# A change to a kernel

A Trainium2 kernel in Tile. Each change is traced through the code before it is run; then its result is given, and at the end why.

## The inputs

From the reference program:

~~~python
D_MODEL = 1024
BATCH = 1
SEQ = 1024
DEPTH = 1
DEC_BATCH = 8
DEC_SEQ = 16
PAST_LEN = 1024
CHUNK = 64
Q_BLOCK = 128
HG_HEADS = 4
HG_DK = 128
HG_DV = 128
MLA_HEADS = 4
MLA_NOPE = 128
MLA_ROPE = 64
MLA_V = 128
Q_LORA = 384
KV_LORA = 256
ROPE_THETA = 10000.0
MLA_SCALE = (MLA_NOPE + MLA_ROPE) ** -0.5
MIX_WIDTH = HG_HEADS * HG_DV + MLA_HEADS * MLA_V
IN_WIDTH = 2 * HG_HEADS * HG_DK + 2 * HG_HEADS * HG_DV + Q_LORA + KV_LORA + MLA_ROPE
D_FF = 2816
CONV_W = 3
EPS = 1e-6
kernel_name = 'hymba_hgrn2_mla_convglu_adaln_stream_step'
_drawn_inputs = setup_inputs
def setup_inputs(seed: int = 0) -> dict:
    key = jax.random.key(seed)
    ks = jax.random.split(key, 26)
    D = D_MODEL
    L = DEPTH
    def nrm(k, shape, scale):
        return jax.random.normal(k, shape, jnp.float32) * scale
    return {
        'x_prompt': nrm(ks[0], (BATCH, SEQ, D), 1.0),
        'x_sample': nrm(ks[1], (DEC_BATCH, DEC_SEQ, D), 1.0),
        'c_prompt': nrm(ks[2], (BATCH, D), 1.0),
        'c_sample': nrm(ks[3], (DEC_BATCH, D), 1.0),
        'cache_kv_latent': nrm(ks[4], (L, DEC_BATCH, PAST_LEN, KV_LORA), 1.0),
        'cache_k_rope': nrm(ks[5], (L, DEC_BATCH, PAST_LEN, MLA_ROPE), 1.0),
        'state_hgrn': nrm(ks[6], (L, DEC_BATCH, HG_HEADS, HG_DK, HG_DV), 0.5),
        'state_ffn_conv': nrm(ks[7], (L, DEC_BATCH, CONV_W - 1, D_FF), 1.0),
        'w_ada': nrm(ks[8], (L, D, 6 * D), 0.5 * D ** -0.5),
        'b_ada': nrm(ks[9], (L, 6 * D), 0.01),
        'norm_mix_gain': 1.0 + nrm(ks[10], (L, D), 0.02),
        'w_in': nrm(ks[11], (L, D, IN_WIDTH), D ** -0.5),
        'hg_lb_logits': nrm(ks[12], (L + 1, HG_HEADS * HG_DK), 0.1),
        'hg_norm_gain': 1.0 + nrm(ks[13], (L, HG_DV), 0.02),
        'mla_q_norm_gain': 1.0 + nrm(ks[14], (L, Q_LORA), 0.02),
        'mla_kv_norm_gain': 1.0 + nrm(ks[15], (L, KV_LORA), 0.02),
        'w_uq': nrm(ks[16], (L, Q_LORA, MLA_HEADS * (MLA_NOPE + MLA_ROPE)), Q_LORA ** -0.5),
        'w_uk': nrm(ks[17], (L, KV_LORA, MLA_HEADS, MLA_NOPE), KV_LORA ** -0.5),
        'w_uv': nrm(ks[18], (L, KV_LORA, MLA_HEADS, MLA_V), KV_LORA ** -0.5),
        'w_out': nrm(ks[19], (L, MIX_WIDTH, D), MIX_WIDTH ** -0.5),
        'norm_ffn_gain': 1.0 + nrm(ks[20], (L, D), 0.02),
        'w_up': nrm(ks[21], (L, D, 2 * D_FF), D ** -0.5),
        'conv_w': nrm(ks[22], (L, CONV_W, D_FF), CONV_W ** -0.5),
        'conv_b': nrm(ks[23], (L, D_FF), 0.01),
        'w_down': nrm(ks[24], (L, D_FF, D), D_FF ** -0.5),
        'final_norm_gain': 1.0 + nrm(ks[25], (D,), 0.02),
    }
def setup_inputs(seed=0):
    import zlib
    import numpy as np
    out = dict(_drawn_inputs(seed))
    spreads = {}
    factors = {'cache_kv_latent': 5.074,
     'cache_k_rope': 8.0,
     'norm_mix_gain': 2.996,
     'hg_norm_gain': 8.0,
     'mla_q_norm_gain': 8.0,
     'mla_kv_norm_gain': 3.011,
     'w_uq': 2.827,
     'w_uk': 3.138,
     'norm_ffn_gain': 8.876,
     'conv_b': 37.322,
     'final_norm_gain': 7.757}
    for name, (base, spread) in spreads.items():
        noise = np.random.default_rng([zlib.crc32(name.encode()), seed]).standard_normal(out[name].shape)
        drawn = base * np.exp(spread * noise) if base else spread * noise
        out[name] = __import__('jax').numpy.asarray(drawn.astype(out[name].dtype))
    for name, factor in factors.items():
        out[name] = (out[name] * factor).astype(out[name].dtype)
    return out
~~~

## The kernel

This version passes the check below. Parts that the changes do not touch are left out, as marked.

~~~python
import math
from contextlib import ExitStack
from itertools import chain
import numpy as np
import concourse.bacc as bacc
import concourse.bass as bass
import concourse.tile as tile
from concourse import mybir
from concourse.bass_utils import run_bass_kernel_spmd
F32 = mybir.dt.float32
F32R = mybir.dt.float32r
U8 = mybir.dt.uint8
AF = mybir.ActivationFunctionType
ALU = mybir.AluOpType
AX = mybir.AxisListType
P = 128
DM = 1024
SEQ = 1024
NB = 8
DS = 16
NSMP = NB * DS
T = SEQ + NSMP
PAST = 1024
HH = 4
QL = 384
KVL = 256
ROPE = 64
DFF = 2816
NFF = DFF // P
EPS = 1e-6
SCALE = (128 + 64) ** -0.5
HSCALE = 128 ** -0.5
KT = DM // P
TG = 384
NTG = 3
NT = T // P
HALF = T // 4
EXT = 2 + SEQ + NB * (DS + 2)
CV = EXT - 2
NEG = -3.0e38
SH1, SC1, G1, SH2, SC2, G2 = range(6)
ADA_BLOCKS = (
    [((SC1, i), (SH1, i)) for i in range(8)]
    + [((G1, 2 * i), (G1, 2 * i + 1)) for i in range(4)]
    + [((SC2, i), (SH2, i)) for i in range(8)]
    + [((G2, 2 * i), (G2, 2 * i + 1)) for i in range(4)]
)
V_BADA = 0
V_GMIX = 48
V_GFFN = 56
V_GFIN = 64
V_QG = 72
V_KVG = 75
V_HGG = 77
V_LB = 78
V_CW = 86
V_CB = 152
NV = 174
FB11, FB22, FB21, FT1, FT2, FT3, FT4 = range(7)
LEVELS = (0, 1, 2, 4, 8, 16)
def _masks():
    m = np.zeros((P, len(LEVELS), 32), np.float32)
    s = np.arange(P) % 32
    t = np.arange(32)
    for i, h in enumerate(LEVELS):
        if h == 0:
            ok = s[:, None] == t[None, :]
        else:
            ok = (
                (s[:, None] // (2 * h) == t[None, :] // (2 * h))
                & ((s[:, None] // h) % 2 == 0)
                & ((t[None, :] // h) % 2 == 1)
            )
        m[:, i] = ok
    return m
def _rope_tables():
    half = ROPE // 2
    inv = (10000.0 ** (-np.arange(half) / half)).astype(np.float32)
    pos = np.concatenate([np.arange(SEQ), np.tile(PAST + np.arange(DS), NB)]).astype(np.float32)
    ang = (pos[None, :] * inv[:, None]).astype(np.float32)
    cos = np.cos(ang.astype(np.float64)).astype(np.float32)
    sin = np.sin(ang.astype(np.float64)).astype(np.float32)
    return np.tile(cos, (4, 1)), np.concatenate([-sin, sin, -sin, sin], 0)
def layout(i):
    f = np.float32
    g = {k: np.asarray(v) for k, v in i.items()}
    c = np.ascontiguousarray
    x = np.concatenate([g["x_prompt"].reshape(SEQ, DM), g["x_sample"].reshape(NSMP, DM)], 0)
    r = {"x": c(x.T.reshape(KT, P, T))}
    cc = np.zeros((32, DM), f)
# ... lines 91 to 98 left out
    def unit(a):
        return a.reshape(a.shape[0] // P, P, a.shape[1]).transpose(1, 0, 2)
    def cols(a, o, n=P):
        return unit(a[:, o:o + n])
# ... lines 103 to 128 left out
    def ch(a):
        return a.reshape(-1, P).T
# ... lines 131 to 146 left out
OUTS = {
# ... lines 148 to 172 left out
class Layer:
    def __init__(self, tc, I, O, ctx):
        self.tc, self.nc, self.I, self.O = tc, tc.nc, I, O
        e = ctx.enter_context
        self.cp = e(tc.tile_pool(name="cp", bufs=1))
        self.pp = e(tc.tile_pool(name="pp", bufs=1, space=bass.MemoryType.PSUM))
        self.dp = e(tc.tile_pool(name="dp", bufs=1, space=bass.MemoryType.DRAM))
        self.wp = e(tc.tile_pool(name="wp", bufs=1))
        self.up = e(tc.tile_pool(name="up", bufs=1))
        self.n = 0
        self.slabs = {}
        self.bg, self.slow = [], []
    def name(self, s):
        self.n += 1
        return f"{s}{self.n}"
    def u(self, shape=(P, T), dt=F32, s="u"):
        return self.up.tile(list(shape), dt, tag="u", bufs=24, name=self.name(s))
    def b(self, shape=(P, T), dt=F32, s="b"):
        return self.up.tile(list(shape), dt, tag="b", bufs=12, name=self.name(s))
    def s(self, shape, dt=F32):
        return self.up.tile(list(shape), dt, tag="s", bufs=6, name=self.name("s"))
    def t(self, n=1, k="t"):
        return self.up.tile([P, n], F32, tag="t", bufs=12, name=self.name(k))
    def ps(self, tag="mm"):
        return self.pp.tile([P, 512], F32, tag=tag, bufs=4, name=self.name(tag))
    def w(self, shape, dt=F32):
        return self.wp.tile(list(shape), dt, tag="w", bufs=7, name=self.name("w"))
    def slab(self, kind, i, dt):
        if (kind, i, dt) not in self.slabs:
            self.slabs.pop((kind, i, F32 if dt == F32R else F32R), None)
            n = self.name(kind)
            if kind == "W":
                t = self.wp.tile([P, DM], dt, tag="w", bufs=7, name=n)
            else:
                t = self.up.tile([P, T if kind == "U" else EXT], dt, tag=kind.lower(), bufs=24 if kind == "U" else 12, name=n)
            self.slabs[kind, i, dt] = t
        return self.slabs[kind, i, dt]
    def U(self, i, n=T):
        return self.slab("U", i, F32R)[:, :n]
    def B(self, i, n=T, dt=F32):
        return self.slab("B", i, dt)[:, :n]
    def W(self, i, dt=F32R, n=DM):
        return self.slab("W", i, dt)[:, :n]
    def const(self, shape, dt=F32):
        return self.cp.tile(list(shape), dt, name=self.name("c"))
    def step(self, n):
        for _ in range(n):
            self.advance(self.bg)
        for _ in range(2):
            self.advance(self.slow)
    def advance(self, gens):
        for g in list(gens):
            if next(g, self) is self:
                gens.remove(g)
    def drain(self, gens=None):
        while gens or (gens is None and self.bg):
            self.advance(gens or self.bg)
    def wload(self, src, shape, eng=None, new=None):
        nc = self.nc
        w = new or self.w
        raw, hi, lo = w(shape), w(shape, F32R), w(shape, F32R)
# ... lines 234 to 242 left out
        return hi, lo
    def split(self, hi, lo, raw):
        self.nc.scalar.copy(hi, raw)
        self.nc.vector.tensor_sub(lo, raw, hi.bitcast(F32))
    def mm3(self, out, w, x, start, stop):
        mm = self.nc.tensor.matmul
        mm(out, lhsT=w[0], rhs=x[0], start=start, stop=False)
        mm(out, lhsT=w[0], rhs=x[1], start=False, stop=False)
        mm(out, lhsT=w[1], rhs=x[0], start=False, stop=stop)
    def rstd(self, r, v, l):
        nc = self.nc
        nc.scalar.activation(l, v, AF.Ln)
        nc.scalar.activation(r, l, AF.Exp, scale=-0.5)
        nc.vector.tensor_mul(l, r, r)
        nc.vector.scalar_tensor_tensor(l, v, -0.5, l, op0=ALU.mult, op1=ALU.mult)
        nc.vector.scalar_tensor_tensor(r, l, 1.5, r, op0=ALU.add, op1=ALU.mult)
    def ms(self, v, sq, n, tag="bg"):
        nc = self.nc
        w = sq.shape[-1]
        for o in range(0, w, 512):
            m = min(512, w - o)
            p = self.ps(tag)
            nc.tensor.matmul(p[:, :m], lhsT=self.ones, rhs=sq[:, o:o + m], start=True, stop=True)
            nc.vector.tensor_scalar(v[:, o:o + m], p[:, :m], 1.0 / n, EPS, op0=ALU.mult, op1=ALU.add)
    def explog(self):
        self.tc.keep_in_program_order(self.nc.scalar.preload_act_table_set("natural_log_exp_and_others"))
    def constants(self):
        nc, I = self.nc, self.I
        self.vec = self.const([P, NV])
        cst = self.const([P, 2 * P + 24])
        self.ident, self.ones = cst[:, :P], cst[:, P:2 * P]
        self.sel, self.of4, self.of2 = cst[:, 2 * P:2 * P + 18], cst[:, 2 * P + 18:2 * P + 22], cst[:, 2 * P + 22:]
        self.msk = self.const([P, len(LEVELS), 32], U8)
        self.mod = self.const([P, 6, KT, 9])
# ... lines 277 to 284 left out
        self.xs = [self.b(s="x") for _ in range(KT)]
# ... lines 286 to 290 left out
    def prepare(self):
        nc, I = self.nc, self.I
# ... lines 293 to 300 left out
        V = self.vec
# ... lines 302 to 316 left out
    def masks(self):
        mf = self.s([P, len(LEVELS), 32])
        self.nc.sync.dma_start(mf, self.I["msk"])
        self.nc.vector.tensor_copy(self.msk, mf)
    def ada_load(self, b, new=None):
        w = [(new or self.u)([P, 4, 256], s="wa") for _ in range(2)]
        for i in range(2):
            self.nc.sync.dma_start(w[i], self.I["w_ada"][b, :, 4 * i:4 * i + 4])
        return w
    def ada_mm(self, part, sc, w, first, last):
        for half in range(2):
            for j in range(4):
                self.nc.tensor.matmul(
                    part[32 * j:32 * j + 32, :256], lhsT=sc[:, 4 * half + j], rhs=w[half][:, j],
                    start=first and half == 0, stop=last and half == 1, tile_position=(0, 32 * j),
                )
    def ada_out(self, part, bs):
        nc = self.nc
        n = len(bs)
# ... lines 336 to 338 left out
        res = self.ps("bg")
# ... lines 340 to 352 left out
    def ada(self, b, w):
        part = self.ps("bg")
        self.ada_mm(part, self.sc[0], w, True, True)
        yield from self.ada_out(part, (b,))
    def ada_rest(self):
        for b in range(8, 24, 2):
            part = None
            for i in range(2):
                w = self.ada_load(b + i, self.b)
                yield
                part = part or self.ps("bg")
                self.ada_mm(part, self.sc[i], w, i == 0, i == 1)
            yield from self.ada_out(part, (b, b + 1))
    def smod(self, m, i):
        return self.mod[:, m, i, 1:9].unsqueeze(2).to_broadcast([P, NB, DS])
    def modulate(self, t, kt, sc, sh, lo, hi):
        nc = self.nc
        n = min(hi, SEQ) - lo
        if n > 0:
            nc.scalar.activation(t[:, :n], t[:, :n], AF.Identity, bias=self.mod[:, sh, kt, 0:1], scale=self.mod[:, sc, kt, 0:1])
        if hi > SEQ:
            v = t[:, n:].rearrange("p (b t) -> p b t", t=DS)
            nc.vector.tensor_mul(v, v, self.smod(sc, kt))
            nc.vector.tensor_add(v, v, self.smod(sh, kt))
    def front(self):
        nc, I = self.nc, self.I
        cs = [slice(TG * g, TG * g + TG) for g in range(NTG)]
        xs = self.xs
        h = self.h = [(self.u(dt=F32R, s="hh"), self.u(dt=F32R, s="hl")) for _ in range(KT)]
        r = {}
        def load(g):
            for kt in range(KT):
                nc.sync.dma_start(xs[kt][:, cs[g]], I["x"][kt, :, cs[g]])
        def weight(src, shape, new):
            raw, hi, lo = [f(shape, t) for f, t in zip(new, (F32, F32R, F32R))]
            nc.sync.dma_start(raw, src)
            def convert(eng, between=None):
                nc.scalar.copy(hi, raw)
                if between:
                    between()
                eng.tensor_sub(lo, raw, hi.bitcast(F32))
            return (hi, lo), convert
        def stats(g):
            c = cs[g]
            p = self.ps("bg")
# ... lines 398 to 416 left out
        def prep(kt, g):
            lo, hi = TG * g, min(TG * g + TG, SEQ)
            x, sc, sh = xs[kt], self.mod[:, SC1, kt, 0:1], self.mod[:, SH1, kt, 0:1]
            c = slice(lo, hi)
            nc.vector.scalar_tensor_tensor(x[:, c], x[:, c], sc, r[g][:, :hi - lo], op0=ALU.mult, op1=ALU.mult)
            nc.scalar.activation(h[kt][0][:, c], x[:, c], AF.Identity, bias=sh)
            nc.vector.scalar_tensor_tensor(h[kt][1][:, c], x[:, c], sh, h[kt][0][:, c].bitcast(F32), op0=ALU.add, op1=ALU.subtract)
            if hi < TG * g + TG:
                c = slice(SEQ, T)
                nc.vector.tensor_mul(x[:, c], x[:, c], r[g][:, hi - lo:])
                self.modulate(x[:, c], kt, SC1, SH1, SEQ, T)
                self.split(h[kt][0][:, c], h[kt][1][:, c], x[:, c])
        w, u = self.w, self.u
        W, wa = [], []
        banks = []
        def mult_u(i, kt, g, bank=None):
            w, b = W[i][0], bank or banks[i]
            self.mm3(b[:, :TG], (w[0][:, kt], w[1][:, kt]), (h[kt][0][:, cs[g]], h[kt][1][:, cs[g]]), kt == 0, kt == KT - 1)
        def mult_v(kt, j, bank):
            c = slice(P * j, P * j + P)
            w = W[3 + kt // 4][0]
            self.mm3(bank[:, :256], (h[kt][0][:, c], h[kt][1][:, c]), (w[0][:, kt % 4], w[1][:, kt % 4]), kt == 0, kt == KT - 1)
        def unit_w(j):
            W.append(weight(I["w_in"][j], [P, KT, P], (w, w, w)))
        def half_w(i, new):
            W.append(weight(I["w_hi"][0, :, 4 * i:4 * i + 4], [P, 4, 256], new))
# ... lines 443 to 458 left out
            banks += [self.ps("mm") for _ in range(4)] + [self.ps("bg") for _ in range(2)]
# ... lines 460 to 471 left out
                def us():
                    for i in range(2 if kt < 1 else 3):
                        for k in range(0 if i == 2 and kt == 1 else kt, kt + 1):
                            mult_u(i, k, 0)
                def vs_(n):
                    for k in range(0 if n == 2 else n, n + 1):
                        for j in range(3):
                            mult_v(k, j, banks[3 + j])
# ... lines 480 to 496 left out
        def out_u(i, g, bank):
            if i == 2:
                nc.scalar.mul(outs[i][:, cs[g]], bank[:, :TG], HSCALE)
            else:
                nc.scalar.copy(outs[i][:, cs[g]], bank[:, :TG])
        def out_v(j, bank):
            for i in range(2):
                nc.scalar.copy(vs[i][:, j], bank[:, P * i:P * i + P])
# ... lines 505 to 509 left out
            b = [self.ps("mm") for _ in range(3)]
# ... lines 511 to 523 left out
                p = self.ps("mm")
# ... lines 525 to 528 left out
    def fill(self):
        while self.queue and len(self.ahead) < 2:
            self.ahead.append(self.wload(*self.queue.pop(0)))
    def next_weight(self):
        self.fill()
        w = self.ahead.pop(0)
        self.fill()
        return w
    def unit(self, j, scale=None, steps=4, new=None):
        nc = self.nc
        w = self.next_weight()
# ... lines 540 to 551 left out
        return o
    def vpair(self, pr, steps=3):
        nc = self.nc
        ws = [self.next_weight() for _ in range(2)]
# ... lines 556 to 568 left out
    def hgrn(self, hd, hf, hg, hq, v):
        nc, I = self.nc, self.I
# ... lines 571 to 585 left out
        A = self.s([P, NT, 32])
        AF_ = self.b([P, NT, P], s="AF")
        nc.gpsimd.memset(AF_, 0.0)
        for li, h in enumerate(LEVELS + (32,)):
# ... lines 590 to 592 left out
            else:
                X = self.b(s="X")
                def vw(a, i):
                    return a[:, :ns].rearrange("p (n two h) -> p n two h", two=2, h=h)[:, :, i]
# ... lines 597 to 612 left out
            pb = self.ps("bg")
# ... lines 614 to 635 left out
        X = self.b([P, 8, 2, 64], s="X")
        def half(a, i):
            return a[:, :SEQ].rearrange("p (j c t) -> p j c t", c=2, t=64)[:, :, i]
# ... lines 639 to 649 left out
        pb = self.ps("bg")
# ... lines 651 to 661 left out
            pb = self.ps("bg")
# ... lines 663 to 666 left out
        S = self.b([P, 8, P], s="S")
        for o in range(0, 8, 4):
            pb = self.ps("bg")
# ... lines 670 to 683 left out
        pu = [self.ps("bg") for _ in range(2)]
# ... lines 685 to 691 left out
        pb = self.ps("bg")
# ... lines 693 to 699 left out
        ot, sq = self.b(s="ot"), self.b(s="sq")
# ... lines 701 to 703 left out
            pb = self.ps("bg")
# ... lines 705 to 720 left out
            p = self.ps("bg")[:, :TG]
# ... lines 722 to 729 left out
    def phase_b(self):
        self.mix = [self.dp.tile([P, T], F32, name=self.name("mix")) for _ in range(8)]
# ... lines 732 to 749 left out
        acc, sq = self.b(s="acc"), self.b(s="sq")
# ... lines 751 to 778 left out
    def latent_q(self, cq):
        yield from self.normed(cq, V_QG, QL)
        for t in cq:
            hi, lo = self.u(dt=F32R, s="cqh"), self.u(dt=F32R, s="cql")
            self.split(hi, lo, t)
            self.cqs.append((hi, lo))
            yield
    def latent_kv(self, lat):
        nc = self.nc
        yield from self.normed(lat, V_KVG, KVL)
        for j, t in enumerate(lat):
            nc.scalar.dma_start(self.O["lat_o"][j], t)
            hi, lo = self.b([P, SEQ], F32R, s="lh"), self.b([P, SEQ], F32R, s="ll")
            self.split(hi, lo, t[:, :SEQ])
            nc.gpsimd.tensor_copy(self.lat_s[:, j], t[:, SEQ:])
            self.lats.append((hi, lo))
            yield
    def rope_k(self, kp):
        nc = self.nc
        yield from self.rope(kp, self.b)
        nc.scalar.dma_start(self.O["kpe_o"], kp[:ROPE])
        self.kph, self.kpl = self.b([P, SEQ], F32R, s="kh"), self.b([P, SEQ], F32R, s="kl")
        self.split(self.kph, self.kpl, kp[:, :SEQ])
        nc.scalar.copy(self.kp_s, kp[:, SEQ:])
        yield
# ... lines 804 to 821 left out
        nc, I, V = self.nc, self.I, self.vec
# ... lines 823 to 832 left out
        lat.append(self.unit(15, steps=2, new=self.b))
        lat.append(self.unit(16, steps=2, new=self.b))
# ... lines 835 to 842 left out
        order = (4, 0, 1, 2, 3, 5)
# ... lines 844 to 886 left out
    def keys(self, pr):
        nc = self.nc
        K = []
# ... lines 890 to 901 left out
        V = []
# ... lines 903 to 917 left out
        for p, _ in pieces:
# ... lines 919 to 936 left out
        nc, mm = self.nc, self.nc.tensor.matmul
# ... lines 938 to 966 left out
            pb = self.ps("bg")
# ... lines 968 to 981 left out
        po = self.ps("bg")
# ... lines 983 to 994 left out
    def sample_mla(self):
        nc, I, mm = self.nc, self.I, self.nc.tensor.matmul
# ... lines 997 to 1000 left out
            p = self.ps("bg")
# ... lines 1002 to 1006 left out
        p = self.ps("bg")
# ... lines 1008 to 1010 left out
        for pr in range(NB // 2):
# ... lines 1012 to 1041 left out
            pb = self.ps("bg")
# ... lines 1043 to 1046 left out
                ps.append(self.ps("bg"))
# ... lines 1048 to 1068 left out
            PT = self.u([P, NT, P], s="PT")
            for o in range(0, NT, 4):
                m = min(4, NT - o)
                pb = self.ps("bg")
# ... lines 1073 to 1077 left out
            po = self.ps("bg")
# ... lines 1079 to 1085 left out
            pb = self.ps("bg")
# ... lines 1087 to 1094 left out
        pb = self.ps("bg")
# ... lines 1096 to 1103 left out
    def phase_c(self):
# ... lines 1105 to 1107 left out
        for pr in range(2):
            K, V = self.keys(pr)
# ... lines 1110 to 1123 left out
        self.values(soft[0], soft[1], self.weights_t(soft[1], soft[2]), soft[3])
    def sumsq(self, acc, x, first, eng=None):
        nc = self.nc
        eng = eng or nc.gpsimd
        if first:
            nc.scalar.activation(acc, x, AF.Square)
        else:
            sq = self.s([P, TG])
            nc.scalar.activation(sq, x, AF.Square)
            eng.tensor_add(acc, acc, sq)
    def out_weights(self):
        nc = self.nc
        while self.queue and not self.ahead:
            i = self.n_out % 2
            self.n_out += 1
            raw, hi, lo = [a.rearrange("p (k n) -> p k n", n=P) for a in (self.W(5 + i, F32), self.W(2 * i), self.W(2 * i + 1))]
            nc.sync.dma_start(raw, self.I["w_out"][self.queue.pop(0)])
            with self.tc.high_priority():
                nc.scalar.copy(hi, raw)
                nc.vector.tensor_sub(lo[:, :7], raw[:, :7], hi[:, :7].bitcast(F32))
                nc.gpsimd.tensor_sub(lo[:, 7:], raw[:, 7:], hi[:, 7:].bitcast(F32))
            self.ahead.append((hi, lo))
    def mixed(self, hf, ms):
        nc = self.nc
        n = 2 * HALF
        for k in range(0, KT, 2):
            raw, hi, lo = self.u([P, 2, n], s="mr"), self.u([P, 2, n], F32R, s="mh"), self.u([P, 2, n], F32R, s="ml")
            for i in range(2):
                nc.sync.dma_start(raw[:, i], self.mix[k + i][:, n * hf:n * hf + n])
            self.split(hi, lo, raw)
            ms += [(hi[:, i], lo[:, i]) for i in range(2)]
            yield
    def x2_slab(self, hf, k):
        if hf == 1 and k > 1:
            if k not in self.x2_more:
                self.x2_more[k] = self.u([P, 2, 2 * HALF], s="x2")
            return self.x2_more[k]
        return self.B((4, 6)[hf] + k).rearrange("p (two n) -> p two n", two=2)
    def proj_out(self, hf, ms, steps):
        nc = self.nc
        n = 2 * HALF
        base = n * hf
        st = self.B((10, 8)[hf]).rearrange("p (two n) -> p two n", two=2)
        acc, sq = st[:, 0], st[:, 1]
        self.x2_more, kept = {}, self.kept
        order = ((0, 1, 2, 3, 4, 5, 6, 7), (6, 7, 0, 1, 2, 3, 4, 5))[hf]
        for i, d in enumerate(order):
            x2 = self.x2_slab(hf, d % 4)[:, d // 4]
            nc.sync.dma_start(x2, self.I["x"][d, :, base:base + n])
            if hf and i < 2:
                w = kept[i]
            else:
                w = self.ahead.pop(0)
            if i < KT - 1 if hf == 0 else i:
                self.out_weights()
            self.kept = self.kept[-1:] + [w]
            for c in (slice(0, HALF), slice(HALF, n)):
                p = self.ps()
                for k in range(KT):
                    self.mm3(p[:, :HALF], (w[0][:, k], w[1][:, k]), [a[:, c] for a in ms[k]], k == 0, k == KT - 1)
                self.residual(x2[:, c], p, d, base + c.start, G1)
                self.step(steps)
            nc.scalar.dma_start(self.x2d[d][:, base:base + n], x2)
            nc.scalar.activation(sq if i else acc, x2, AF.Square)
            if i:
                nc.vector.tensor_add(acc, acc, sq)
        return acc
    def form_slabs(self, hf):
        if hf == 0:
            s = [self.U(i) for i in range(14)]
        else:
            s = [self.U(i) for i in range(14, 20)] + [self.B(i, T, F32R) for i in range(4, 8)] + [self.U(i) for i in range(20, 24)]
        s = [a.rearrange("p (k n) -> p k n", n=HALF) for a in s]
        order = (FB11, FB21, FB22, FT1, FT2, FT4, FT3)
        return {f: (s[2 * i], s[2 * i + 1]) for i, f in enumerate(order)}
    def norm2(self, hf, acc, forms):
        nc = self.nc
        n = 2 * HALF
        base = n * hf
        rv = self.B((11, 3)[hf]).rearrange("p (two n) -> p two n", two=2)
        r, v = rv[:, 0], rv[:, 1]
        for i in range(2):
            c = slice(HALF * i, HALF * i + HALF)
            p = self.ps("bg")[:, :HALF]
            nc.tensor.matmul(p, lhsT=self.ones, rhs=acc[:, c], start=True, stop=True)
            nc.vector.tensor_scalar(v[:, c], p, 1.0 / DM, EPS, op0=ALU.mult, op1=ALU.add)
        yield
        self.rstd(r, v, acc if hf == 0 else self.B(2, n))
        yield
        xs = [self.x2_slab(hf, k) for k in range(4)]
        forms.update(self.form_slabs(hf))
        if hf == 0:
            bs = [self.B(i).rearrange("p (k n) -> p k n", n=HALF) for i in range(4)]
        else:
            bs = [self.B(2).rearrange("p (k n) -> p k n", n=HALF)] + [self.u([P, 4, HALF], s="nb") for _ in range(3)]
        b12, b11, b22, b21 = bs
        for k in (2, 3, 0, 1):
            x = xs[k]
            nc.vector.tensor_mul(x, x, r.unsqueeze(1).to_broadcast([P, 2, n]))
            for i, outs in enumerate(((b12, b11), (b22, b21))):
                d = k + 4 * i
                for c, o in enumerate(outs):
                    lo = base + HALF * c
                    m = max(0, min(HALF, SEQ - lo))
                    nc.scalar.activation(o[:, k, :m], x[:, i, HALF * c:HALF * c + m], AF.Identity, bias=self.mod[:, SH2, d, 0:1], scale=self.mod[:, SC2, d, 0:1])
                    if m < HALF:
                        y, z = [a.rearrange("p (b t) -> p b t", t=DS) for a in (x[:, i, HALF * c + m:HALF * c + HALF], o[:, k, m:])]
                        nc.gpsimd.tensor_mul(z, y, self.smod(SC2, d))
                        nc.gpsimd.tensor_add(z, z, self.smod(SH2, d))
            yield
        def split(f, x):
            self.split(*forms[f], x)
        split(FB11, b11)
        yield
        split(FB21, b21)
        yield
        nc.vector.tensor_sub(b11, b12, b11)
        split(FB22, b22)
        yield
        nc.vector.tensor_sub(b12, b22, b12)
        nc.vector.tensor_sub(b22, b22, b11)
        split(FT1, b11)
        yield
        split(FT2, b22)
        nc.vector.tensor_sub(b21, b21, b22)
        yield
        split(FT4, b21)
        yield
        split(FT3, b12)
        yield
    def residual(self, x2, p, d, lo, m):
        nc = self.nc
        n = x2.shape[-1]
        k = min(n, SEQ - lo)
        nc.vector.scalar_tensor_tensor(x2[:, :k], p[:, :k], self.mod[:, m, d, 0:1], x2[:, :k], op0=ALU.mult, op1=ALU.add)
        if k < n:
            t = self.tmp()
            nc.vector.tensor_mul(t.rearrange("p (b t) -> p b t", t=DS), p[:, k:n].rearrange("p (b t) -> p b t", t=DS), self.smod(m, d))
            (nc.gpsimd if m == G1 else nc.vector).tensor_add(x2[:, k:], x2[:, k:], t)
    def phase_d(self):
        self.x2d = [self.dp.tile([P, T], F32, name=self.name("x2d")) for _ in range(KT)]
        self.forms = {}, {}
        ms0, ms1 = [], []
        self.drain([self.mixed(0, ms0)])
        self.bg = [chain(*self.bg, self.mixed(1, ms1))]
        acc0 = self.proj_out(0, ms0, 2)
        self.drain()
        self.drain(self.slow) if self.slow else None
        self.bg.append(self.norm2(0, acc0, self.forms[0]))
        for _ in range(6):
            self.advance(self.bg)
        acc1 = self.proj_out(1, ms1, 1)
        self.drain()
        self.prep = self.prepare_up(0)
        self.pieces = [next(self.prep) for _ in range(7)]
        self.drain([self.norm2(1, acc1, self.forms[1])])
    def prepare_up(self, j):
        nc, I = self.nc, self.I
        a, v = [self.B(i, DM).rearrange("p (k n) -> p k n", n=P) for i in (10, 11)]
        nc.sync.dma_start(a, I["w_up"][j, 0])
        nc.sync.dma_start(v, I["w_up"][j, 1])
        yield
        def form(i, x):
            t = self.W(i).rearrange("p (two k n) -> p two k n", two=2, n=P)
            self.split(t[:, 0], t[:, 1], x)
            return t[:, 0], t[:, 1]
        hi, lo = [self.W(i).rearrange("p (k n) -> p k n", n=P) for i in (0, 1)]
        self.split(hi, lo, a)
        yield [(hi[:, :4], lo[:, :4]), (hi[:, 4:], lo[:, 4:])]
        s1 = self.slab("B", 9, F32)[:, T // 2:T // 2 + 512].rearrange("p (k n) -> p k n", n=P)
        nc.vector.tensor_add(s1, v[:, :4], v[:, 4:])
        nc.vector.tensor_sub(v[:, :4], a[:, :4], v[:, :4])
        nc.vector.tensor_sub(a[:, :4], s1, a[:, :4])
        yield form(2, a[:, :4])
        yield form(3, s1)
        yield form(4, v[:, :4])
        yield form(5, v[:, 4:])
        nc.vector.tensor_sub(a[:, 4:], a[:, 4:], a[:, :4])
        yield form(6, a[:, 4:])
    def tmp(self):
        return self.s([P, P])
    def ffn(self):
        nc = self.nc
        self.gd = [self.dp.tile([P, T], F32, name=self.name("gd")) for _ in range(NFF)]
        sin, sout = self.s([P, NFF, NB, 2]), self.s([P, NFF, 9, 2])
        nc.sync.dma_start(sin, self.I["st_c"])
        for j in range(NFF):
            self.up_pair(j, sin, sout)
        nc.scalar.dma_start(self.O["cv_o"], sout)
        self.down()
    def up_pair(self, j, sin, sout):
        nc, V = self.nc, self.vec
        e = self.slab("B", (1, 3)[j % 2], F32)
        c, v = self.slab("B", 2, F32), self.B(0 if j < NFF - 1 else 1)
        nc.gpsimd.memset(e[:, :2], 0.0)
        nc.gpsimd.tensor_copy(self.seqs(e, 2)[:, :, :2], sin[:, j])
        (_, (a11, a12), s2, s1, s3, a22, s4) = self.pieces
        nxt = self.prepare_up(j + 1) if j + 1 < NFF else iter(())
        self.pieces = [next(nxt, None)]
        X, Y, W = {}, {}, {}
        p1, u3 = [self.slab("B", i, F32)[:, :T // 2].rearrange("p (h n) -> p h n", h=2) for i in (8, 9)]
        u2 = self.slab("B", 8, F32)[:, T // 2:T].rearrange("p (h n) -> p h n", h=2)
        def mult(acc, w, f, h, start, stop):
            hi, lo = self.forms[h][f]
            out = acc[h][:, :HALF]
            for k in range(4):
                for i, (l, x) in enumerate(((w[0], hi), (w[0], lo), (w[1], hi))):
                    nc.tensor.matmul(out, lhsT=l[:, k], rhs=x[:, k], start=start and k == 0 and i == 0, stop=stop and k == 3 and i == 2, skip_group_check=True)
        def snap(t, h):
            nc.scalar.copy(t[:, h], X[h][:, :HALF])
        def put_a(s, acc, h, i):
            lo = 2 * HALF * h + HALF * i
            hi = min(lo + HALF, SEQ)
            nc.vector.tensor_add(e[:, 2 + lo:2 + hi], s[:, h, :hi - lo], acc[h][:, :hi - lo])
            if hi - lo < HALF:
                x, y = [q.rearrange("p (b t) -> p b t", t=DS) for q in (s[:, h, hi - lo:], acc[h][:, hi - lo:HALF])]
                nc.vector.tensor_add(self.seqs(e, 2)[:, :, 2:], x, y)
        def do_p1(h):
            X[h] = self.ps("mm")
            mult(X, a11, FB11, h, True, True)
            snap(p1, h)
        def do_p2(h):
            Y[h] = self.ps("bg")
            mult(Y, a12, FB21, h, True, True)
            put_a(p1, Y, h, 1)
        def do_p6(h):
            mult(X, s2, FT2, h, False, True)
            snap(u2, h)
        def do_p5(h):
            W[h] = self.ps("bg")
            mult(W, s1, FT1, h, True, True)
        def do_p7(h):
            mult(X, s3, FT3, h, False, True)
            snap(u3, h)
            o = 2 * HALF * h
            nc.vector.tensor_add(v[:, o:o + HALF], u3[:, h], W[h][:, :HALF])
        def do_p4(h):
            mult(X, a22, FT4, h, False, True)
            o = 2 * HALF * h + HALF
            nc.scalar.copy(v[:, o:o + HALF], X[h][:, :HALF])
        def do_p3(h):
            mult(W, s4, FB22, h, False, True)
            put_a(u2, W, h, 0)
        steps = (do_p1, do_p2, do_p6, do_p5, do_p7, do_p4, do_p3)
        def more():
            self.pieces.append(next(nxt, None))
        if j in (0, NFF - 1):
            for h in range(2):
                for f in steps:
                    f(h)
            for _ in range(5):
                more()
        else:
            for i, f in enumerate(steps):
                for h in range(2):
                    f(h)
                if i >= 2:
                    more()
        nc.gpsimd.tensor_copy(sout[:, j, :NB], e[:, SEQ:SEQ + 18 * 8].rearrange("p (n c) -> p n c", c=18)[:, :, :2])
        nc.gpsimd.tensor_copy(sout[:, j, NB], e[:, EXT - 2:])
        w = [V[:, V_CW + NFF * i + j:V_CW + NFF * i + j + 1] for i in range(3)]
        nc.scalar.activation(c[:, :CV], e[:, :CV], AF.Identity, bias=V[:, V_CB + j:V_CB + j + 1], scale=w[0])
        for i in (1, 2):
            nc.vector.scalar_tensor_tensor(c[:, :CV], e[:, i:i + CV], w[i], c[:, :CV], op0=ALU.mult, op1=ALU.add)
        nc.scalar.activation(c[:, :CV], c[:, :CV], AF.Gelu)
        nc.vector.tensor_mul(v[:, :SEQ], v[:, :SEQ], c[:, :SEQ])
        vs = v[:, SEQ:].rearrange("p (b t) -> p b t", t=DS)
        nc.vector.tensor_mul(vs, vs, self.seqs(c, 2)[:, :, :DS])
        nc.scalar.dma_start(self.gd[j], v)
        more()
    def down(self):
        nc, I, V = self.nc, self.I, self.vec
        LAST = 2
        count = 0
        def two(a):
            return a[:, :896].rearrange("p (two n) -> p two n", two=2)
        wraw = [self.B(10, DM), self.B(11, DM)] + [self.W(i, F32) for i in range(4)]
        graw = [self.B(0, 896)] + [self.W(i, F32, 896) for i in (4, 5)]
        def load(jp, c):
# ... lines 1403 to 1423 left out
            pd = [self.ps("bg" if d < 4 else "mm") for d in range(KT - 1)]
            def mult(d, j, w, g):
                self.mm3(pd[d][:, :n], [a[:, P * d:P * d + P] for a in w], g, j == 0, j == NFF - 1)
# ... lines 1427 to 1434 left out
            pd.append(self.ps("mm"))
# ... lines 1436 to 1461 left out
        self.drain()
    def seqs(self, a, o):
        return a[:, SEQ + o:SEQ + o + NB * (DS + 2)].rearrange("p (b t) -> p b t", t=DS + 2)
    def pool_d(self, c):
        return (1, 2, 4) if c.start == 0 else () if c.stop == T else (1, 2, 3, 5, 6, 7)
    def final(self, c, x2, parts, v, r):
        nc = self.nc
        last = c.start == 0
# ... lines 1470 to 1487 left out
def body(tc, I, O):
    with ExitStack() as ctx:
        L = Layer(tc, I, O, ctx)
        L.constants()
        L.phase_b()
        L.phase_c()
        L.phase_d()
        L.ffn()
def kernel(**inputs):
    arrays = layout(inputs)
    nc = bacc.Bacc("TRN2", target_bir_lowering=False, num_devices=1)
    I = {k: nc.dram_tensor(f"in_{k}", a.shape, mybir.dt.from_np(a.dtype), kind="ExternalInput").ap() for k, a in arrays.items()}
    O = {k: nc.dram_tensor(f"out_{k}", list(s), F32, kind="ExternalOutput").ap() for k, s in OUTS.items()}
    with tile.TileContext(nc) as tc:
        body(tc, I, O)
    r = run_bass_kernel_spmd(nc, [{f"in_{k}": a for k, a in arrays.items()}], core_ids=[0])
    return unlayout({k: r.results[0][f"out_{k}"] for k in OUTS})
~~~

## The check

Each version is built for the chip and then run in the instruction-level simulator with its race detector on. The run must end, and the outputs must be finite and agree with the reference within bounds. A version can fail by a data race, a semaphore race, a deadlock, NaN or inf, wrong values, a read of memory that it has not written, or a refusal by the build. The simulator fills memory that was never written with NaN and refuses most reads of bytes that still belong to an earlier tile. Tile gives a tile its slot at its first write; tiles of one tag take their slots in the order in which the code first writes them, while other ready work may be reordered; a deadlock over slots is found when the kernel is built.

## Change 1, to the kernel above

~~~diff
--- before.py
+++ after.py
@@ -1,5 +1,5 @@
 import math
-from contextlib import ExitStack
+from contextlib import ExitStack, nullcontext
 from itertools import chain
 import numpy as np
 import concourse.bacc as bacc
@@ -56,7 +56,7 @@
 V_CW = 86
 V_CB = 152
 NV = 174
-FB11, FB22, FB21, FT1, FT2, FT3, FT4 = range(7)
+FB11, FB22, FB21, FT1, FT2, FT3, FT4, FB12 = range(8)
 LEVELS = (0, 1, 2, 4, 8, 16)
 def _masks():
     m = np.zeros((P, len(LEVELS), 32), np.float32)
@@ -1166,6 +1166,7 @@
         st = self.B((10, 8)[hf]).rearrange("p (two n) -> p two n", two=2)
         acc, sq = st[:, 0], st[:, 1]
         self.x2_more, kept = {}, self.kept
+        v = self.B(3, 2 * n)[:, n:] if hf else None
         order = ((0, 1, 2, 3, 4, 5, 6, 7), (6, 7, 0, 1, 2, 3, 4, 5))[hf]
         for i, d in enumerate(order):
             x2 = self.x2_slab(hf, d % 4)[:, d // 4]
@@ -1177,17 +1178,30 @@
             if i < KT - 1 if hf == 0 else i:
                 self.out_weights()
             self.kept = self.kept[-1:] + [w]
+            end = hf == 1 and i == KT - 1
             for c in (slice(0, HALF), slice(HALF, n)):
                 p = self.ps()
                 for k in range(KT):
                     self.mm3(p[:, :HALF], (w[0][:, k], w[1][:, k]), [a[:, c] for a in ms[k]], k == 0, k == KT - 1)
-                self.residual(x2[:, c], p, d, base + c.start, G1)
+                    if end and c.start and k == KT - 2:
+                        self.mean(acc, v, slice(0, HALF))
+                with self.tc.high_priority() if end else nullcontext():
+                    self.residual(x2[:, c], p, d, base + c.start, G1)
+                    if end:
+                        nc.scalar.activation(sq[:, c], x2[:, c], AF.Square)
+                        nc.vector.tensor_add(acc[:, c], acc[:, c], sq[:, c])
                 self.step(steps)
             nc.scalar.dma_start(self.x2d[d][:, base:base + n], x2)
-            nc.scalar.activation(sq if i else acc, x2, AF.Square)
-            if i:
-                nc.vector.tensor_add(acc, acc, sq)
-        return acc
+            if not end:
+                nc.scalar.activation(sq if i else acc, x2, AF.Square)
+                if i:
+                    nc.vector.tensor_add(acc, acc, sq)
+        return acc, sq
+    def mean(self, acc, v, c):
+        nc = self.nc
+        p = self.ps("bg")[:, :HALF]
+        nc.tensor.matmul(p, lhsT=self.ones, rhs=acc[:, c], start=True, stop=True)
+        nc.vector.tensor_scalar(v[:, c], p, 1.0 / DM, EPS, op0=ALU.mult, op1=ALU.add)
     def form_slabs(self, hf):
         if hf == 0:
             s = [self.U(i) for i in range(14)]
@@ -1196,61 +1210,80 @@
         s = [a.rearrange("p (k n) -> p k n", n=HALF) for a in s]
         order = (FB11, FB21, FB22, FT1, FT2, FT4, FT3)
         return {f: (s[2 * i], s[2 * i + 1]) for i, f in enumerate(order)}
-    def norm2(self, hf, acc, forms):
+    def norm2(self, acc, forms):
         nc = self.nc
         n = 2 * HALF
-        base = n * hf
-        rv = self.B((11, 3)[hf]).rearrange("p (two n) -> p two n", two=2)
+        rv = self.B(11).rearrange("p (two n) -> p two n", two=2)
         r, v = rv[:, 0], rv[:, 1]
         for i in range(2):
-            c = slice(HALF * i, HALF * i + HALF)
-            p = self.ps("bg")[:, :HALF]
-            nc.tensor.matmul(p, lhsT=self.ones, rhs=acc[:, c], start=True, stop=True)
-            nc.vector.tensor_scalar(v[:, c], p, 1.0 / DM, EPS, op0=ALU.mult, op1=ALU.add)
-        yield
-        self.rstd(r, v, acc if hf == 0 else self.B(2, n))
-        yield
-        xs = [self.x2_slab(hf, k) for k in range(4)]
-        forms.update(self.form_slabs(hf))
-        if hf == 0:
-            bs = [self.B(i).rearrange("p (k n) -> p k n", n=HALF) for i in range(4)]
-        else:
-            bs = [self.B(2).rearrange("p (k n) -> p k n", n=HALF)] + [self.u([P, 4, HALF], s="nb") for _ in range(3)]
+            self.mean(acc, v, slice(HALF * i, HALF * i + HALF))
+        yield
+        self.rstd(r, v, acc)
+        yield
+        forms.update(self.form_slabs(0))
+        bs = [self.B(i).rearrange("p (k n) -> p k n", n=HALF) for i in range(4)]
         b12, b11, b22, b21 = bs
         for k in (2, 3, 0, 1):
-            x = xs[k]
+            x = self.x2_slab(0, k)
             nc.vector.tensor_mul(x, x, r.unsqueeze(1).to_broadcast([P, 2, n]))
             for i, outs in enumerate(((b12, b11), (b22, b21))):
-                d = k + 4 * i
                 for c, o in enumerate(outs):
-                    lo = base + HALF * c
-                    m = max(0, min(HALF, SEQ - lo))
-                    nc.scalar.activation(o[:, k, :m], x[:, i, HALF * c:HALF * c + m], AF.Identity, bias=self.mod[:, SH2, d, 0:1], scale=self.mod[:, SC2, d, 0:1])
-                    if m < HALF:
-                        y, z = [a.rearrange("p (b t) -> p b t", t=DS) for a in (x[:, i, HALF * c + m:HALF * c + HALF], o[:, k, m:])]
-                        nc.gpsimd.tensor_mul(z, y, self.smod(SC2, d))
-                        nc.gpsimd.tensor_add(z, z, self.smod(SH2, d))
+                    self.shifted(o[:, k], x[:, i, HALF * c:HALF * c + HALF], k + 4 * i)
             yield
-        def split(f, x):
-            self.split(*forms[f], x)
-        split(FB11, b11)
-        yield
-        split(FB21, b21)
-        yield
+        for f, b in ((FB11, b11), (FB21, b21), (FB22, b22)):
+            self.split(*forms[f], b)
+            yield
+        yield from self.sums(bs, forms)
+    def shifted(self, o, x, d):
+        self.nc.scalar.activation(o, x, AF.Identity, bias=self.mod[:, SH2, d, 0:1], scale=self.mod[:, SC2, d, 0:1])
+    def sums(self, bs, forms):
+        nc = self.nc
+        b12, b11, b22, b21 = bs
         nc.vector.tensor_sub(b11, b12, b11)
-        split(FB22, b22)
-        yield
         nc.vector.tensor_sub(b12, b22, b12)
         nc.vector.tensor_sub(b22, b22, b11)
-        split(FT1, b11)
-        yield
-        split(FT2, b22)
+        self.split(*forms[FT2], b22)
+        yield
+        self.split(*forms[FT1], b11)
+        yield
+        self.split(*forms[FT3], b12)
         nc.vector.tensor_sub(b21, b21, b22)
         yield
-        split(FT4, b21)
-        yield
-        split(FT3, b12)
-        yield
+        self.split(*forms[FT4], b21)
+        yield
+    def norm2_late(self, acc, sq, forms):
+        nc = self.nc
+        n = 2 * HALF
+        m = HALF - P
+        rv = self.B(3).rearrange("p (two n) -> p two n", two=2)
+        r, v = rv[:, 0], rv[:, 1]
+        xs = [self.x2_slab(1, k) for k in range(4)]
+        b12 = self.B(2).rearrange("p (k n) -> p k n", n=HALF)
+        b11, b22, b21 = [self.u([P, 4, HALF], s="nb") for _ in range(3)]
+        forms.update(self.form_slabs(1))
+        forms[FB12] = forms[FT1]
+        for c in range(2):
+            cs = slice(HALF * c, HALF * c + HALF)
+            if c:
+                self.mean(acc, v, cs)
+            self.rstd(r[:, cs], v[:, cs], sq[:, cs])
+            for k in (2, 3, 0, 1):
+                x = xs[k][:, :, cs]
+                nc.vector.tensor_mul(x, x, r[:, cs].unsqueeze(1).to_broadcast([P, 2, HALF]))
+                for i, o in enumerate((b12, b22) if c else (b11, b21)):
+                    if c:
+                        nc.gpsimd.tensor_copy(o[:, k, m:], x[:, i, m:])
+                        self.shifted(o[:, k, :m], x[:, i, :m], k + 4 * i)
+                    else:
+                        self.shifted(o[:, k], x[:, i], k + 4 * i)
+            for i, (f, o) in enumerate(((FB12, b12), (FB22, b22)) if c else ((FB11, b11), (FB21, b21))):
+                if c:
+                    z = o[:, :, m:].rearrange("p k (b t) -> p k b t", t=DS)
+                    for op, w in ((nc.vector.tensor_mul, SC2), (nc.vector.tensor_add, SH2)):
+                        op(z, z, self.mod[:, w, 4 * i:4 * i + 4, 1:].unsqueeze(3).to_broadcast([P, 4, NB, DS]))
+                self.split(*forms[f], o)
+            yield
+        yield from self.sums((b12, b11, b22, b21), forms)
     def residual(self, x2, p, d, lo, m):
         nc = self.nc
         n = x2.shape[-1]
@@ -1266,17 +1299,18 @@
         ms0, ms1 = [], []
         self.drain([self.mixed(0, ms0)])
         self.bg = [chain(*self.bg, self.mixed(1, ms1))]
-        acc0 = self.proj_out(0, ms0, 2)
+        acc0, _ = self.proj_out(0, ms0, 2)
         self.drain()
         self.drain(self.slow) if self.slow else None
-        self.bg.append(self.norm2(0, acc0, self.forms[0]))
+        self.bg.append(self.norm2(acc0, self.forms[0]))
         for _ in range(6):
             self.advance(self.bg)
-        acc1 = self.proj_out(1, ms1, 1)
+        acc1, sq1 = self.proj_out(1, ms1, 1)
         self.drain()
         self.prep = self.prepare_up(0)
         self.pieces = [next(self.prep) for _ in range(7)]
-        self.drain([self.norm2(1, acc1, self.forms[1])])
+        self.late = self.norm2_late(acc1, sq1, self.forms[1])
+        next(self.late)
     def prepare_up(self, j):
         nc, I = self.nc, self.I
         a, v = [self.B(i, DM).rearrange("p (k n) -> p k n", n=P) for i in (10, 11)]
@@ -1290,6 +1324,10 @@
         hi, lo = [self.W(i).rearrange("p (k n) -> p k n", n=P) for i in (0, 1)]
         self.split(hi, lo, a)
         yield [(hi[:, :4], lo[:, :4]), (hi[:, 4:], lo[:, 4:])]
+        if j == 0:
+            t = self.U(20, DM).rearrange("p (two k n) -> p two k n", two=2, n=P)
+            self.split(t[:, 0], t[:, 1], v[:, :4])
+            self.v0 = t[:, 0], t[:, 1]
         s1 = self.slab("B", 9, F32)[:, T // 2:T // 2 + 512].rearrange("p (k n) -> p k n", n=P)
         nc.vector.tensor_add(s1, v[:, :4], v[:, 4:])
         nc.vector.tensor_sub(v[:, :4], a[:, :4], v[:, :4])
@@ -1331,8 +1369,10 @@
                     nc.tensor.matmul(out, lhsT=l[:, k], rhs=x[:, k], start=start and k == 0 and i == 0, stop=stop and k == 3 and i == 2, skip_group_check=True)
         def snap(t, h):
             nc.scalar.copy(t[:, h], X[h][:, :HALF])
+        def at(h, i):
+            return 2 * HALF * h + HALF * (i if h == 0 else 1 - i)
         def put_a(s, acc, h, i):
-            lo = 2 * HALF * h + HALF * i
+            lo = at(h, i)
             hi = min(lo + HALF, SEQ)
             nc.vector.tensor_add(e[:, 2 + lo:2 + hi], s[:, h, :hi - lo], acc[h][:, :hi - lo])
             if hi - lo < HALF:
@@ -1355,11 +1395,11 @@
         def do_p7(h):
             mult(X, s3, FT3, h, False, True)
             snap(u3, h)
-            o = 2 * HALF * h
+            o = at(h, 0)
             nc.vector.tensor_add(v[:, o:o + HALF], u3[:, h], W[h][:, :HALF])
         def do_p4(h):
             mult(X, a22, FT4, h, False, True)
-            o = 2 * HALF * h + HALF
+            o = at(h, 1)
             nc.scalar.copy(v[:, o:o + HALF], X[h][:, :HALF])
         def do_p3(h):
             mult(W, s4, FB22, h, False, True)
@@ -1367,12 +1407,40 @@
         steps = (do_p1, do_p2, do_p6, do_p5, do_p7, do_p4, do_p3)
         def more():
             self.pieces.append(next(nxt, None))
-        if j in (0, NFF - 1):
+        def plain(i, f1, f2, tag, order):
+            g, u = self.ps(tag), self.ps(tag)
+            ws = ((a11, a12), (self.v0, a22))
+            seq = [(k, q, b) for k in order for q in range(2) for b in range(2)] if i else [(k, q, b) for q in range(2) for k in order for b in range(2)]
+            for k, q, b in seq:
+                hi, lo = self.forms[1][(f1, f2)[b]]
+                w = ws[q][b]
+                self.mm3((g, u)[q][:, :HALF], (w[0][:, k], w[1][:, k]), (hi[:, k], lo[:, k]), k == order[0] and b == 0, k == order[-1] and b == 1)
+            lo = at(1, i)
+            hi = min(lo + HALF, SEQ)
+            nc.scalar.copy(e[:, 2 + lo:2 + hi], g[:, :hi - lo])
+            if hi - lo < HALF:
+                nc.scalar.copy(self.seqs(e, 2)[:, :, 2:], g[:, hi - lo:HALF].rearrange("p (b t) -> p b t", t=DS))
+            nc.scalar.copy(v[:, lo:lo + HALF], u[:, :HALF])
+        if j == 0:
+            for i, f in enumerate(steps):
+                f(0)
+                if i == 1:
+                    next(self.late)
+            plain(1, FB11, FB21, "mm", (2, 3, 0, 1))
+            plain(0, FB12, FB22, "bg", (2, 3, 0, 1))
+            more()
+            next(self.late)
+            next(self.late)
+            more()
+            more()
+            for _ in self.late:
+                pass
+            for _ in range(2):
+                more()
+        elif j == NFF - 1:
             for h in range(2):
                 for f in steps:
                     f(h)
-            for _ in range(5):
-                more()
         else:
             for i, f in enumerate(steps):
                 for h in range(2):
~~~

### Trace

**1. The diff, hunk by hunk.**
- Import of `nullcontext`; a new key `FB12` = 7.
- `proj_out`: takes `v` from `B(3)`; the last `d` of half 1 squares and sums by column half, and calls `mean` (one `bg` bank) inside the last `mm3` loop; it returns `acc, sq`.
- `norm2` serves half 0 only; `shifted` and `sums` are factored out; the order in `sums` becomes FT2, FT1, FT3, FT4.
- `norm2_late`: half 1; B(2), B(3), three `u` tiles, form slabs, and `FB12` sharing FT1's pair.
- `phase_d`: runs `norm2_late` to its first yield after the seven pieces.
- `prepare_up(0)`: splits `v[:, :4]` into `U(20)`, kept as `self.v0`.
- `up_pair`: `at` swaps the halves of h = 1; `plain` uses two banks of `mm` or `bg`; j = 0 interleaves `late`.

**2. Does the early `mean` on half 1 meet live data in B(3)?** In `norm2` for half 0, `B(3)` is `b21`. That generator yields 2 + 4 + 3 + 4 = 13 times. Six advances come before `proj_out(1)`, and `self.step(1)` runs after each column half. By d number 7, second column, 6 + 15 = 21 advances have been made, so the generator has ended and `b21` is finished in code order. `v` is columns 576 to 1151 of B(3), and `rv[:, 1]` in `norm2_late` is the same range. Column half 0 of `acc` is complete, because the residual, square and add for `c.start == 0` are coded before the second loop's k = 6. The means of the two column halves are each written before their `rstd`. This closes.

**3. Are the new operands legal?** HALF is 288, m = 288 − 128 = 160. `o[:, k, m:]` and `x[:, i, m:]` are [128, 128], both SBUF, which GpSimd may copy. `z` is [128, 4, 8, 16]; the modulation slice [128, 4, 8] is unsqueezed to [128, 4, 8, 1] and broadcast to match. In half 1, column half 1 starts at 576 + 288 = 864 and SEQ − 864 = 160, which agrees with m. `shifted` on the first 160 columns and the sample arithmetic on the last 128 cover the tile.

**4. Does `at` agree with the forms?** For half 1, `norm2_late` has b11, b21 from column half 0 and b12, b22 from column half 1, the same meaning as before. `sums` needs T1 = b12 − b11, T3 = b22 − b12, T2 = b22 − T1, T4 = b21 − T2. With h = 1 the halves swap only if b11 and b12 swapped meaning. In the Winograd sequence used, the first column pair (P1 + P2) is a11·b11 + a12·b21, written by `put_a(p1, Y, h, 1)`. For h = 1, `at(1, 1)` = 576 + 0, which is column half 0, where b11 and b21 come from. For h = 0, `at(0, 1)` = 288, and there `outs` is `(b12, b11)`, so b11 is column half 1. Both agree. `plain(1, FB11, FB21)` writes 576 and `plain(0, FB12, FB22)` writes 864: also consistent.

**5. Are `v0` and FB12 read before being overwritten?** `v0` lives in U(20), which is FT4's hi slab; FB12 shares B(4), B(5) with FT1. The second `next(self.late)` (c = 1, writing FB12 and FB22) is after `do_p2(0)` and before both `plain` calls. FT1 and FT4 are written by advances after both. Same tiles, so Tile orders those writes after the reads. Closed for data order; the slots remain.

**6. Which `u` slab is which form in half 1?** `s` is U14..U19, B4..B7, U20..U23 and `order = (FB11, FB21, FB22, FT1, FT2, FT4, FT3)`. So FB11 = U14, U15; FB21 = U16, U17; FB22 = U18, U19; FT1 = B4, B5; FT2 = B6, B7; FT4 = U20, U21; FT3 = U22, U23. Tag `u` has `bufs=24`.

**7. Count the `u` slots by first write.** Half 0's forms hold U0..U13: 14, read by every `up_pair` to j = 21. `x2_more` holds 2 (k = 2, 3). The `ms1` tiles end with `proj_out(1)`.
- `prepare_up(0)` writes U20: 14 + 2 + 1 = 17.
- c = 0 writes b11, b21: 19. The FB11 and FB21 splits take U14..U17: 23.
- c = 1 writes b22: 24. After its last `shifted` and copy, the two `x2_more` tiles end: 22. FB22 takes U18, U19: 24.

So it fits exactly up to the second yield; B4, B5 for FB12 come from the `b` tag.

**8. Run `sums` on from 24.** Live: U0..U19 (20), U20, b11, b22, b21.
- FT2 goes to B6, B7, whose old F32 contents (x2 of k = 0, 1) were last read in c = 1. No `u` slot.
- FT1 goes to B4, B5; b11 is last read there and ends: 23.
- `self.split(*forms[FT3], b12)` writes U22 (24), then U23. U23 needs a slot: does b22 block it? b22's last read is `nc.vector.tensor_sub(b21, b21, b22)`, coded after the split. It makes no first write, so it is ready work that can go ahead; b22 then ends and U23 takes its slot. Live: 20 + U20 + U22 + U23 + b21 = 24.
- `self.split(*forms[FT4], b21)`: `nc.scalar.copy(hi, raw)` writes U20, already held. `nc.vector.tensor_sub(lo, raw, ...)` first writes U21 while reading b21 as `raw`. U21 is a 25th tile.

**9. Can any of the 24 end before that?** b21 cannot: its last reader is the very instruction waiting for the slot. U20 is read as FT4 hi by `do_p4(1)` from j = 1. U14..U19, U22, U23 are h = 1 forms read from j = 1 to 21. U0..U13 are read to j = 21, and reaching j = 21 needs the weight slabs rewritten after j = 1's h = 1 products, which themselves read U21. Nothing frees a slot: the first write of U21 waits on its own completion.

**10. Does the earlier version escape this?** Its order was FT4 before FT3, and U20 was not yet held. At FT4: 20 + b21 + U20 + U21 = 23. Then b21 ended and FT3, from `b12` in B(2), made 20 + 4 = 24. The new holding of U20 alone does not exceed 24; putting FT3 ahead of FT4 does.

**11. Remaining places.** `plain` opens two `mm` or two `bg` banks, four of each existing; earlier ones are X[0] in `mm` and Y, W, the mean in `bg`, all evacuated. Each group has its own bank, as the Trainium skill's PSUM page wants when groups open at once on the same quadrants both use `first_mm`. The start and stop flags fall on first and last k with b = 0 and b = 1. Pieces: one initial plus `more` three times, twice, and the final one give seven. The partly left-out code (`constants`, `prepare`, `down`) does not bear on the count; any further `u` tile would only raise it.

**12. Forecast.** Data order, operands and arithmetic hold where traced. The one fault is certain on every schedule: 25 simultaneous tiles of tag `u` on 24 slots at FT4's lo in half 1, with b21 held by its own reader. The slot deadlock should be found while the kernel is built.

Verdict before the run: it deadlocks (chance of passing: 4 in 100).

### Result

The version deadlocked.

~~~text
DeadlockException: Deadlock detected!
Tile W1340_13035 (needed by I-13062, InstDMACopy from kernel.py::1477) is waiting for a slot of tag 'w' of pool 'wp' (bufs=7); all of that tag's slots are held by W1022_6802, W1023_6803, W1163_8126, W1164_8129, W1165_8133, W987_6697, W988_6698.
Tile B1346_13041 (needed by I-13575, InstDMACopy from kernel.py::1513) is waiting for a slot of tag 'b' of pool 'up' (bufs=12); all of that tag's slots are held by B1019_6798, B1112_7540, B1129_7566, B1130_7567, B1131_7568, B1132_7569, B1133_7590, B1162_8118, B1175_8145, B1176_8146, B1177_8147, B1178_8148.
Tile U1179_8149 (needed by I-8457, InstTensorTensor from kernel.py::246) is waiting for a slot of tag 'u' of pool 'up' (bufs=24); all of that tag's slots are held by U1115_7552, U1116_7553, U1117_7554, U1118_7555, U1119_7556, U1120_7557, U1121_7558, U1122_7559, U1123_7560, U1124_7561, U1125_7562, U1126_7563, U1127_7564, U1128_7565, U1161_8115, U1169_8139, U1170_8140, U1171_8141, U1172_8142, U1173_8143, U1174_8144, U1180_8150, U1181_8151, nb1168_8138.
Tile mm1227_8928 (needed by I-8929, InstMatmult from kernel.py::1369) is waiting for a slot of tag 'mm' of pool 'pp' (bufs=4); all of that tag's slots are held by mm1215_8492, mm1220_8696, mm1221_8710, mm1226_8914.
If the tiles on a line above must be live at the same time, raise bufs= for their tag or give some of them another tag.
  line 1569, in kernel: with tile.TileContext(nc) as tc:
~~~

## Trying a fix

Steps 8 and 9 found this: the u line's waiting U1179 is U21, first written by line 246's subtraction; nb1168 is b21, its input. U1161 is U20, while U1180 and U1181 are FT3's pair. Writing FT4 before FT3 keeps v0 and frees b21 in time.

~~~diff
--- before.py
+++ after.py
@@ -1247,8 +1247,8 @@
         self.split(*forms[FT1], b11)
         yield
+        nc.vector.tensor_sub(b21, b21, b22)
+        self.split(*forms[FT4], b21)
+        yield
         self.split(*forms[FT3], b12)
-        nc.vector.tensor_sub(b21, b21, b22)
-        yield
-        self.split(*forms[FT4], b21)
         yield
     def norm2_late(self, acc, sq, forms):
~~~

At FT4 the tag u holds U0 to U20, b21 and U21: 23 tiles, or 24 with b22. Then b21 and b22 end, and U22 and U23 bring the count to 24. FT4 still overwrites U20 only after both plain calls, and b12 stays in B(2) until FT3. The yields are unchanged. The exact fit leaves no spare slot, and the deadlock may have hidden a wrong value or a race. Chance of passing: 86 in 100.

The patched version passed the check.

The run confirms that FT4 before FT3 fits the 24 slots with `v0` still in U20, and that the check finds no later fault behind the deadlock; the patched version was not run on a chip. The patch cures the fault for the check. It gives up only the change's order of FT3 ahead of FT4. The run confirms the result, not the slot count at each instant.

## Why change 1 failed

The rule is in the message's last advice: tiles of one tag that are live together must fit `bufs`. A write that needs a slot also cannot wait for a tile that it reads itself. Before the change, FT4 ran ahead of FT3, so `b21` ended before FT3's pair needed slots. Moving `v0` out of U20 alone would not help: with FT3 first, FT4 still makes the count 25.

On a chip. The build stops while the instructions are being ordered, so no program exists and nothing reaches a chip.

The trace in hindsight. The forecast was right, by the right cause. Steps 8 and 9 decided it.

One remark is false, without effect on the forecast. Step 4 says that half 1's `b11` and `b12` keep "the same meaning as before", but the earlier `norm2` filled `b12` from column half 0 and `b11` from column half 1, and `norm2_late` swaps them. That swap is what `at` answers, so the step's conclusion stands. Step 10 holds, and the passing run bears it out: U20 is still held early in the patched version, and restoring the order was enough.

The deadlock message settles step 8's doubt: U23 holds a slot, so `b22` was released by reordered work. The failing build stopped before the data order and values in steps 2 to 5 or the banks in step 11 could be tested; the patched version's run agrees with their conclusions.

To carry over. When a change moves first writes or last reads of tiles that share a tag, recount the live tiles at each first write, and ask whether the write that needs a slot is itself the last reader of a tile holding one, or must come before that reader.
